# A change to a kernel

A Trainium2 kernel in raw Bass. Each change is traced through the code before it is run; then its result is given, and at the end why.

## The inputs

From the reference program:

~~~python
D_MODEL = 1024
BATCH = 1
SEQ = 256
DEPTH = 2
DEC_BATCH = 8
DEC_SEQ = 16
PAST_LEN = 512
CHUNK = 64
N_A = max(1, DEPTH // 2)
N_B = DEPTH - N_A
EPS = 1e-6
D_FF = 2816
PLE_DIM = 256
SSM_EXPAND = 2
D_INNER = SSM_EXPAND * D_MODEL
SSM_HEAD_DIM = 64
SSM_HEADS = D_INNER // SSM_HEAD_DIM
SSM_GROUPS = 4
SSM_HPG = SSM_HEADS // SSM_GROUPS
D_STATE = 128
CONV_W = 4
GN = SSM_GROUPS * D_STATE
CONV_DIM = D_INNER + 2 * GN
IN_A = D_INNER + CONV_DIM + SSM_HEADS
SSD_CHUNK = CHUNK
MLA_HEADS = 16
Q_LORA = 512
KV_LORA = 256
QK_NOPE = 64
QK_ROPE = 32
V_HEAD = 64
ROPE_BASE = 10000.0
ATTN_SCALE = (QK_NOPE + QK_ROPE) ** -0.5
Q_BLOCK = 128
kernel_name = 'yoco_ssd_mla_macaron_stream_step'
~~~

The reference program's inputs, by name, type and shape:

~~~text
x_prompt: float32 [1, 256, 1024]
x_sample: float32 [8, 16, 1024]
p_prompt: float32 [2, 1, 256, 256]
p_sample: float32 [2, 8, 16, 256]
state_conv: float32 [1, 8, 3, 3072]
state_ssm: float32 [1, 8, 32, 64, 128]
cache_kv_latent: float32 [8, 512, 256]
cache_k_rope: float32 [8, 512, 32]
ln_ffn1: float32 [2, 1024]
w1_gate: float32 [2, 1024, 2816]
w1_up: float32 [2, 1024, 2816]
w1_down: float32 [2, 2816, 1024]
ln_mix: float32 [2, 1024]
ln_ffn2: float32 [2, 1024]
w2_gate: float32 [2, 1024, 2816]
w2_up: float32 [2, 1024, 2816]
w2_down: float32 [2, 2816, 1024]
ln_ple: float32 [2, 1024]
w_ple_in: float32 [2, 256, 1024]
w_ple_gate: float32 [2, 1024, 1024]
a_in_proj: float32 [1, 1024, 5152]
a_conv_w: float32 [1, 4, 3072]
a_conv_b: float32 [1, 3072]
a_dt_bias: float32 [1, 32]
a_A_log: float32 [1, 32]
a_D: float32 [1, 32]
a_norm: float32 [1, 2048]
a_out_proj: float32 [1, 2048, 1024]
ln_kv: float32 [1024]
w_kv_a: float32 [1024, 288]
kv_norm: float32 [256]
kr_norm: float32 [32]
w_kv_b: float32 [256, 2048]
k_norm: float32 [64]
b_w_dq: float32 [1, 1024, 512]
b_q_norm: float32 [1, 512]
b_w_q_b: float32 [1, 512, 1536]
b_qn_nope: float32 [1, 64]
b_qn_rope: float32 [1, 32]
b_w_o: float32 [1, 1024, 1024]
~~~

## The kernel

This version passes the check below. Parts that the changes do not touch are left out, as marked.

~~~python
import concourse.bass as bass
from concourse import mybir
from contextlib import ExitStack
import numpy as np
F32 = mybir.dt.float32
F32R = mybir.dt.float32r
ALU = mybir.AluOpType
ACT = mybir.ActivationFunctionType
AX = mybir.AxisListType
P = 128
D_MODEL = 1024
SEQ, STREAMS, STEPS = 256, 8, 16
TOK = SEQ + STREAMS * STEPS
TT = TOK // P
KD = D_MODEL // P
# ... lines 16 to 19 left out
HEADS, HD, GROUPS, N = 32, 64, 4, 128
# ... lines 21 to 25 left out
KEYS = PAST + STEPS
MH, NOPE, ROPE, VH = 16, 64, 32, 64
QD = NOPE + ROPE
Q_LORA, KV_LORA = 512, 256
SCALE = (NOPE + ROPE) ** -0.5
EPS = 1e-6
SLOTS = 4
# ... lines 33 to 37 left out
BASE, WIDTH = {}, []
# ... lines 39 to 44 left out
NORMS = 8
# ... lines 46 to 57 left out
def build(nc, T):
    ctx = ExitStack()
    with ctx:
        def sb(name, shape, dt=F32, c=ctx):
            return c.enter_context(nc.sbuf_tensor(name, shape, dt))
        def sem(name):
            return ctx.enter_context(nc.semaphore(name))
        h = sb("h", [P, KD, TOK])
        xh = sb("xh", [P, KD, TOK], F32R)
        xl = sb("xl", [P, KD, TOK], F32R)
# ... lines 68 to 74 stand in the diff
        rstd = sb("rstd", [P, 2, TOK])
        sqt = sb("sqt", [P, TOK])
        sqacc = sb("sqacc", [P, 2, TOK])
        rows = sb("rows", [P, 2, TT])
        pair = [ctx.enter_context(nc.psum_tensor(f"pair{i}", [P, 2, 512], F32)) for i in range(4)]
        bank = [pair[i // 2][:, i % 2, :] for i in range(8)]
# ... lines 81 to 124 left out
            S = sb("S", [P, STREAMS, 512], F32, ssd)
# ... lines 126 to 137 left out
        with ExitStack() as mla:
            lowA = sb("lowA", [P, 4096], F32, mla)
            lowB = sb("lowB", [P, 4096], F32, mla)
            lowC = sb("lowC", [P, 2048], F32, mla)
# ... lines 142 to 145 left out
            wkh = sb("wkh", [P, 2, MH * NOPE], F32R, mla)
# ... lines 147 to 150 left out
            cTh = sb("cTh", [P, 2, 2, KEYS], F32R, mla)
# ... lines 152 to 155 left out
            rsc = sb("rsc", [P, TT, 8], F32, mla)
# ... lines 157 to 161 left out
            sq5 = sb("sq5", [P, 2, 512], F32, mla)
            rsn = sb("rsn", [P, MH], F32, mla)
            kn = sb("kn", [P, 2, 8 * QD], F32, mla)
            Pb = sb("Pb", [P, 2, 640], F32, mla)
            gq = sb("gq", [P, 3], F32, mla)
            sm = sb("sm", [P, 96], F32, mla)
# ... lines 168 to 182 left out
        q_sin = knf[:, 1408:1536].rearrange("p (h d) -> p h d", h=4)
        PT = rstd
        gr = sq5[:, 1, 480:512]
        rsT = std
        rsT2 = sqt
# ... lines 188 to 195 stand in the diff
        kraw = sq5[:, :, :].rearrange("p a c -> p (a c)")[0:3 * ROPE, 0:KEYS]
        def q_stack(b):
            return (xh if b < STREAMS // 2 else xl)[:, 2 * (b % 4):2 * (b % 4) + 2, SEQ:TOK]
        def k_stack(b):
            return wkh[0:3 * ROPE, b % 2, 0:KEYS]
# ... lines 201 to 203 left out
        blk = sem("blk")
# ... lines 205 to 215 left out
        xl_ready = sem("xl_ready")
# ... lines 217 to 274 left out
        rt_ps = sem("rt_ps")
        rows_ready = sem("rows_ready")
# ... lines 277 to 280 left out
        cT_ready = sem("cT_ready")
# ... lines 282 to 297 left out
        rs_ev = sem("rs_ev")
        rs_st = sem("rs_st")
        rk_ld = [sem(f"rk_ld{i}") for i in range(2)]
        s_added = sem("s_added")
# ... lines 302 to 308 stand in the diff
        q_sum = sem("q_sum")
        q_std = sem("q_std")
        gq_ready = sem("gq_ready")
        qb_evac = sem("qb_evac")
# ... lines 313 to 315 left out
        w_ld = sem("w_ld")
# ... lines 317 to 346 left out
        MIX, PI, PG, KV, DQ, QB, WO = (BASE[x] for x in ("mix", "pi0", "pg0", "kv", "dq", "qb", "wo"))
# ... lines 348 to 350 left out
        EX_BANK = (0, 1, 4, 5)
# ... lines 352 to 354 left out
        CRED = SLOTS
        IN_BANK = (6, 7, 1, 2, 6, 7, 6, 7, 6, 7)
# ... lines 357 to 376 left out
        def tiles(t, w=P):
            return slice(t * w, (t + 1) * w)
        def bc(ap, shape, axis):
            return ap.unsqueeze(axis).broadcast_to(shape)
# ... lines 381 to 396 left out
        def _(sp):
            sp.dma_start(h[:, 0:4, :], T["x"][:, 0:4, :]).then_inc(x_ld[0], 16)
            sp.dma_start(gains[:, :, :], T["gains"]).then_inc(x_ld[0], 16)
            sp.dma_start(raw[:, 0, :], T["stream"][0]).then_inc(raw_loaded[0], 16)
            sp.dma_start(h[:, 4:8, :], T["x"][:, 4:8, :]).then_inc(x_ld[1], 16)
            for r in range(1, SLOTS):
                sp.dma_start(raw[:, r, :], T["stream"][r]).then_inc(raw_loaded[r], 16)
# ... lines 404 to 440 left out
        def _(pool):
            c = [KD]
            def step(ins):
                c[0] += 1
                ins.then_inc(sq_step, 1)
                pool.wait_ge(sq_step, c[0])
# ... lines 447 to 456 left out
            pool.memset(ones[:, :], 1.0).then_inc(filled, 1)
            pool.memset(xp[:, :, :], 0.0).then_inc(filled, 1)
            pool.dma_start(ident[:, :], T["ident"]).then_inc(const_ld, 16)
            for t, name in ((cstate, "cstate"), (cw, "cw"), (dcol, "dcol"), (ang, "ang"), (mask, "mask"),
                            (same, "same"), (ind, "ind"), (par, "par"), (dts, "dts")):
                pool.dma_start(t[:], T[name]).then_inc(const_ld, 16)
# ... lines 463 to 469 left out
            pool.wait_ge(blk, CRED + MIX)
            pool.dma_start(S[:, :, :], T["ssm"][0]).then_inc(s_ld, 16)
            pool.memset(Cm[:, :, :], 0.0).then_inc(filled, 1)
            for g in range(GROUPS):
# ... lines 474 to 485 left out
                pool.dma_start(T["ssm_p"][g], S1[:, :]).then_inc(s1_store, 16)
# ... lines 487 to 493 left out
                pool.dma_start(T["ssm_s"][g], S[:, :, :]).then_inc(s_store, 16)
                if g < GROUPS - 1:
                    pool.wait_ge(s_store, 16 * (g + 1))
                    pool.dma_start(S[:, :, :], T["ssm"][g + 1]).then_inc(s_ld, 16)
            c[0] += KD
            pool.wait_ge(cout_ready, KC)
            pool.dma_start(T["conv"], cout[:, :, :]).then_inc(out_st, 16)
# ... lines 501 to 504 left out
            pool.dma_start(praw, T["p"][0]).then_inc(p_ld, 16)
            pool.dma_start(kvg, T["kvg"]).then_inc(p_ld, 16)
            pool.dma_start(cosr[:], T["cos"]).then_inc(p_ld, 16)
            pool.dma_start(sinr[:], T["sin"]).then_inc(p_ld, 16)
            pool.memset(krow[:, :, :], 0.0).then_inc(filled, 1)
            squares(3)
            squares(4)
            pool.wait_ge(kv_done, TT)
            pool.dma_start(T["kvl"], ckv[:, :, :]).then_inc(out_st, 16)
# ... lines 514 to 520 stand in the diff
            pool.dma_start(wv[:], T["wv"]).then_inc(w_ld, 16)
            pool.wait_ge(gq_ready, 2)
            for e in range(4 * TT):
                t, H2, x, qr = e % TT, ROPE // 2, q_rope(e), q_rows(e)[:, :, NOPE:QD]
                xs_ = q_sin
                pool.wait_ge(qb_evac, e + 1)
# ... lines 527 to 531 left out
                pool.tensor_tensor(qr[:, :, H2:ROPE], qr[:, :, H2:ROPE], xs_[:, :, 0:H2], ALU.add).then_inc(q_rows_ready, 1)
            pool.wait_ge(out_st, 16 * 3)
            pool.wait_ge(cT_ready, 1)
            pool.dma_start(mk, T["mk"]).then_inc(mask_ld, 16)
            pool.dma_start(kr_rows, krT[NOPE:QD, SEQ:TOK]).then_inc(rope_ld, 16)
            pool.memset(Pb[:, :, KEYS:640], 0.0).then_inc(filled, 1)
            for b in range(STREAMS):
                if b >= 2:
                    pool.wait_ge(past_ps, 8 * (b - 1))
                pool.dma_start(cTb[:, b % 2, :, 0:PAST], T["cacheT"][b]).then_inc(c_ld[b % 2], 16)
# ... lines 542 to 545 left out
                elif b == 3:
                    pool.wait_ge(stack_hi, 2)
                    for x in (xh, xl):
                        for r in range(2):
                            pool.dma_start(x[ROPE * r:ROPE * r + ROPE, :, SEQ:TOK], x[NOPE:QD, :, SEQ:TOK]).then_inc(rope_ld, 16)
            for x in range(0, MH, MH // 4):
                pool.wait_ge(qk_ps, x + MH // 4)
                pool.dma_start(wkT[0:QD, x:x + MH // 4], T["wkT"][:, x:x + MH // 4]).then_inc(wkT_ld, 16)
            def past_keys(b):
                if b < 2:
                    pool.wait_ge(past_ps, 8 * (STREAMS - 1 + b))
                    pool.dma_start(cTb[:, b, :, 0:PAST], T["cacheT"][b]).then_inc(c_ld[b], 16)
                else:
                    pool.wait_ge(qc_ps, 8)
                    pool.wait_ge(past_lo, STREAMS + b)
                    pool.dma_start(craw, T["cacheT"][b]).then_inc(c_ld[b % 2], 16)
            def past_rope(b):
# ... lines 563 to 566 left out
                pool.dma_start(kraw[:, 0:PAST], T["krcT"][b]).then_inc(rope_ld, 16)
# ... lines 568 to 587 left out
            pool.dma_start(praw, T["p"][1]).then_inc(p_ld, 16)
            squares(7)
            for k in range(KD):
                pool.wait_ge(h_new, 8 * NORMS + k + 1)
                pool.dma_start(T["y"][:, k, :], h[:, k, :]).then_inc(out_st, 16)
            pool.wait_ge(out_st, 16 * (3 + KD))
        @block.scalar
        def _(act):
            A = nc.scalar.activation
            c = [0]
            def step(ins):
                c[0] += 1
                ins.then_inc(act_chain, 1)
                act.wait_ge(act_chain, c[0])
            def hi_split(n, i=0):
                if n >= NBLK:
                    return
                r = n % SLOTS
                act.wait_ge(raw_loaded[r], i * 16 + 16 * (n // SLOTS + 1))
                act.wait_ge(blk, i * SLOTS + (n + 1))
                w = WIDTH[n]
                A(whi[:, r, 0:w], raw[:, r, 0:w], ACT.Copy).then_inc(hi_ready, 1)
            def norm_std(m):
                act.preload_act_table(ACT.Sqrt)
                act.wait_ge(ms_ready, m + (m < 5))
                A(std[:, :], bank[NORM_BANK[m]][:, 0:TOK], ACT.Sqrt, bias=EPS, scale=1.0 / D_MODEL).then_inc(std_ready, 1)
# ... lines 614 to 684 left out
            def in_proj(g, b):
# ... lines 686 to 691 left out
                if b < 6:
# ... lines 693 to 695 left out
                    A(cy[:, s, 0:CW], xp[:, s, 0:CW], ACT.Identity, bias=cw[:, ch, CONV_W:CONV_W + 1],
                      scale=cw[:, ch, 0:1]).then_inc(c0_ready, 1)
# ... lines 698 to 810 left out
            A(rows[:, 0, :], bank[5][:, 0:TT], ACT.Sqrt, bias=EPS, scale=1.0 / D_INNER).then_inc(y_std, 1)
            hi_split(n + 3)
            act.wait_ge(y_sum_ps, 2)
            A(rstd[:, 0, :], bank[5][:, 0:TOK], ACT.Copy).then_inc(y_std, 1)
# ... lines 815 to 832 left out
            act.wait_ge(blk, CRED + PG + KD)
# ... lines 834 to 838 left out
            def token_std(m, x):
                act.wait_ge(rt_ps, x + 1)
                A(rows[:, x, :], bank[4][:, 0:TT], ACT.Sqrt, bias=EPS, scale=1.0 / D_MODEL).then_inc(row_std, 1)
            token_std(4, 0)
            norm_std(4)
            for t in range(TT):
                act.wait_ge(kvr_ready, t + 1)
                A(sq5[:, 0, 0:256], kvr[:, t, 0:256], ACT.Square, accum_out=rsc[:, t, 0:1])
                step(A(sq5[:, 0, 256:288], kvr[:, t, 256:288], ACT.Square, accum_out=rsc[:, t, 1:2]))
                A(rsc[:, t, 2:3], rsc[:, t, 0:1], ACT.Sqrt, bias=EPS, scale=1.0 / KV_LORA)
                A(rsc[:, t, 3:4], rsc[:, t, 1:2], ACT.Sqrt, bias=EPS, scale=1.0 / ROPE).then_inc(kv_std, 1)
            gate_up(2)
            act.wait_ge(cT_ps, 1)
            for k in range(2):
# ... lines 853 to 878 stand in the diff
                src = bank[6 + e % 2][0:QD, :].rearrange("p (h t) -> p h t", h=4)
                if t < 2:
                    A(Qp[0:QD, 4 * cg:4 * cg + 4, tiles(t)], src, ACT.Copy, scale=gq[0:QD, 2:3]).then_inc(q_kept, 1)
                else:
                    A(Qs[0:QD, :, 4 * cg:4 * cg + 4, :],
                      bank[6 + e % 2][0:QD, :].rearrange("p (h b q) -> p b h q", h=4, q=STEPS),
                      ACT.Copy, scale=gq[0:QD, 2:3]).then_inc(q_kept, 1)
            act.wait_ge(gq_ready, 1)
            for cg in range(4):
# ... lines 888 to 893 stand in the diff
                        q_square(0)
                    if t < 2:
                        q_square(e + 1)
                    o = 24 * (e % 2)
                    act.wait_ge(q_sum, e + 1)
                    A(sm[:, o + 8:o + 12], sm[:, o:o + 4], ACT.Sqrt, bias=EPS, scale=1.0 / NOPE)
                    A(sm[:, o + 12:o + 16], sm[:, o + 4:o + 8], ACT.Sqrt, bias=EPS, scale=1.0 / ROPE).then_inc(q_std, 1)
# ... lines 901 to 904 left out
            def key_square(w):
# ... lines 906 to 909 left out
                A(sq5[:, w % 2, :], bank[EX_BANK[w % 4]][:, :], ACT.Square).then_inc(key_sq, 1)
# ... lines 911 to 920 left out
            for w in range(ITEMS):
                if w + 1 < ITEMS:
                    key_square(w + 1)
                o = 48 + 24 * (w % 2)
                act.wait_ge(key_sum, w + 1)
# ... lines 926 to 932 stand in the diff
                act.wait_ge(vp_ps, v + 1)
                A(Vp[:, v // 2, 512 * (v % 2):512 * (v % 2) + 512], bank[6 + v % 2][:, :], ACT.Copy).then_inc(vp_ev, 1)
            def past_split(b):
                act.wait_ge(c_ld[b % 2], 16 * (b // 2 + 1))
                A(cTh[:, b % 2, :, 0:PAST], cTb[:, b % 2, :, 0:PAST], ACT.Copy).then_inc(past_hi, 1)
            def past_square(w):
# ... lines 939 to 943 left out
                A(kn[:, w % 2, 0:512], bank[w % 2][:, :], ACT.Square).then_inc(past_sq, 1)
            def p_exp(x):
# ... lines 946 to 948 left out
                A(Pb[:, s, 128:384], Pb[:, s, 128:384], ACT.Exp, bias=sm[:, o + 3:o + 4], scale=SCALE,
                  accum_out=sm[:, o + 5:o + 6]).then_inc(p_exp_ready, 1)
# ... lines 951 to 955 left out
            def p_turned(x):
                act.wait_ge(pt_ps, x + 1)
                A(PT[:, x % 2, :], bank[2 if x % 2 else 6][:, 0:384], ACT.Copy).then_inc(pt_ev, 1)
# ... lines 959 to 962 left out
            def keys_split(b):
# ... lines 964 to 968 left out
                A(cTh[:, s, :, PAST:KEYS], cT[:, :, SEQ + STEPS * b:SEQ + STEPS * b + STEPS], ACT.Copy).then_inc(past_hi, 1)
            value_evac(3)
            past_split(1)
            for y in range(MH // 2):
# ... lines 973 to 976 left out
                if y == 0:
                    A(rsT2[0:MH, P:2 * P], bank[2][0:MH, 384:512], ACT.Copy).then_inc(rs_ev, 1)
# ... lines 979 to 984 left out
                else:
# ... lines 986 to 988 left out
                    A(rsT2[0:6 * MH, 0:P], bank[2][0:6 * MH, 3 * P:4 * P], ACT.Copy).then_inc(rs_ev, 1)
                past_square(8 * y + 5)
                act.wait_ge(po_ps, 2 * y + 2)
                A(xh[:, y, 0:SEQ], bank[7 if y % 2 else 3][:, 0:SEQ], ACT.Copy).then_inc(oh_ready, 1)
# ... lines 993 to 995 left out
                if y in (1, 2):
                    z = (xh, xl)[y - 1]
                    act.wait_ge(q_kept, 12)
                    A(z[NOPE:QD, :, SEQ:TOK], Qs[NOPE:QD, 4 * y - 4:4 * y, :, :].rearrange("p b h q -> p (b h q)").rearrange(
                        "p (k c) -> p k c", k=KD), ACT.Copy).then_inc(stack_hi, 1)
                past_square(8 * y + 7)
                if y == MH // 2 - 2:
                    act.wait_ge(past_sum, 48)
                    A(ksq[:, :, 0:6], ksq[:, :, 0:6], ACT.Sqrt, bias=EPS, scale=1.0 / NOPE).then_inc(past_std, 1)
            def rope_split(b):
# ... lines 1006 to 1008 left out
                A(k_stack(b), kraw, ACT.Copy).then_inc(stack_hi, 1)
            act.wait_ge(past_sum, 8 * STREAMS)
            A(ksq[:, :, 6:8], ksq[:, :, 6:8], ACT.Sqrt, bias=EPS, scale=1.0 / NOPE).then_inc(past_std, 1)
# ... lines 1012 to 1020 left out
            def s_exp(u):
                s, o = u % 2, 64 + 8 * (u % 2)
                act.wait_ge(s_max_ready, u + 1)
                A(Pb[:, s, 0:KEYS], Pb[:, s, 0:KEYS], ACT.Exp, bias=sm[:, o + 2:o + 3], scale=SCALE,
                  accum_out=sm[:, o + 4:o + 5]).then_inc(s_exp_ready, 1)
# ... lines 1026 to 1076 left out
        def _(dve):
            V = nc.vector
            c = [0]
            def step(ins):
                c[0] += 1
                ins.then_inc(dve_chain, 1)
                dve.wait_ge(dve_chain, c[0])
            def lo_split(n, i=0):
                if n >= NBLK:
                    return
                r, w = n % SLOTS, WIDTH[n]
                dve.wait_ge(hi_ready, i * SLOTS + (n + 1))
                V.tensor_tensor(wlo[:, r, 0:w], raw[:, r, 0:w], whi[:, r, 0:w].bitcast(F32),
                                ALU.subtract).then_inc(lo_ready, 1)
# ... lines 1091 to 1185 left out
            def evac(g, b):
                n, s = in_block(g, b), b % 2
                dve.wait_ge(blk, CRED + n + 1)
                src = bank[IN_BANK[b]]
# ... lines 1190 to 1328 left out
            def residual(b):
# ... lines 1330 to 1332 left out
                if b < 3:
                    dve.wait_ge(f_evac, 8 * (GROUPS - 1) + 2 * b + 2)
                    src = facc[:, two, :]
                else:
                    dve.wait_ge(blk, CRED + out_block(GROUPS - 1, b) + 1)
                    src = f_pair(GROUPS - 1, b)
# ... lines 1339 to 1403 left out
            V.tensor_tensor(std[:, :].rearrange("p (t l) -> p t l", t=TT), bc(ident[:, :], (P, TT, P), 1),
                            bc(rows[:, 0, :], (P, TT, P), 2), ALU.mult).then_inc(y_rstd, 1)
# ... lines 1406 to 1443 left out
            def token_rows(x):
                dve.wait_ge(row_std, x + 1)
                V.reciprocal(rows[:, x, :], rows[:, x, :]).then_inc(rows_ready, 1)
                dve.wait_ge(rows_ready, x + 1)
            token_rows(0)
            dve.wait_ge(blk, CRED + KV + 3)
# ... lines 1450 to 1455 left out
            for t in range(TT):
# ... lines 1457 to 1461 left out
                step(V.scalar_tensor_tensor(out=x, in0=kvr[:, t, 256:288], scalar=rsc[:, t, 5:6], in1=kvg[:, 256:288],
                                            op0=ALU.mult, op1=ALU.mult))
                kr = krow[:, t, NOPE:QD]
                V.tensor_tensor(krot[:, t, 1, :], x, sinr[:, t, :], ALU.mult)
                step(V.tensor_tensor(kr, x, cosr[:, t, :], ALU.mult))
                V.tensor_tensor(kr[:, 0:H2], kr[:, 0:H2], krot[:, t, 1, H2:ROPE], ALU.subtract)
# ... lines 1468 to 1490 stand in the diff
                v = sq5[:, e % 2, 0:384].rearrange("p (h d) -> p h d", h=4)
                V.reduce_sum(sm[:, o:o + 4], v[:, :, 0:NOPE], axis=AX.X)
                V.reduce_sum(sm[:, o + 4:o + 8], v[:, :, NOPE:QD], axis=AX.X).then_inc(q_sum, 1)
            for cg in range(4):
# ... lines 1495 to 1500 stand in the diff
                    if e == 0:
                        q_sums(0)
                    if t < 2:
                        q_sums(e + 1)
                    dve.wait_ge(q_std, e + 1)
                    step(V.reciprocal(sm[:, o + 16:o + 24], sm[:, o + 8:o + 16]))
                    if e >= 3:
                        dve.wait_ge(q_turn_ps, e - 2)
                    if e >= 2:
# ... lines 1510 to 1518 stand in the diff
                o = 48 + 24 * (w % 2)
                dve.wait_ge(key_sq, w + 1)
                V.reduce_sum(sm[:, o:o + 8], sq5[:, w % 2, :].rearrange("p (h d) -> p h d", h=8), axis=AX.X).then_inc(key_sum, 1)
            key_sums(0)
            for w in range(ITEMS):
# ... lines 1524 to 1527 left out
                if w >= 4:
                    V.reciprocal(rsn[:, 8 * (w - 4):8 * (w - 4) + 8], sm[:, o + 8:o + 16]).then_inc(key_rows_ready, 1)
# ... lines 1530 to 1535 left out
                src = bank[EX_BANK[w % 4]][:, :].rearrange("p (h d) -> p h d", h=8)
                kv_ = kn[:, w % 2, :].rearrange("p (h d) -> p h d", h=8)
                V.tensor_copy(kv_[:, :, NOPE:QD], bc(krow[:, w // 2, NOPE:QD], (P, 8, ROPE), 1))
                V.tensor_tensor(kv_[:, :, 0:NOPE], src, bc(sm[:, o + 16:o + 24], (P, 8, NOPE), 2), ALU.mult).then_inc(key_rows_ready, 1)
            def key_weights(k):
                dve.wait_ge(wk_hi, k + 1)
                V.tensor_tensor(wkl[:, k, :], wk[:, k, :], wkh[:, k, :].bitcast(F32), ALU.subtract).then_inc(wk_lo, 1)
            def past_split(b):
                dve.wait_ge(past_hi, b + 1)
                V.tensor_tensor(cTl[:, b % 2, :, 0:PAST], cTb[:, b % 2, :, 0:PAST], cTh[:, b % 2, :, 0:PAST].bitcast(F32),
                                ALU.subtract).then_inc(past_lo, 1)
            def past_sums(w):
                b, st, g = w // 8, w // 2 % 4, w % 2
                dve.wait_ge(past_sq, w + 1)
                V.reduce_sum(ksq[:, st, b, 8 * g:8 * g + 8], kn[:, w % 2, 0:512].rearrange("p (h d) -> p h d", h=8),
                             axis=AX.X).then_inc(past_sum, 1)
            def p_max(x):
# ... lines 1553 to 1556 left out
                V.tensor_tensor(Pb[:, s, 0:384], bank[4 + s][:, 0:384], mk, ALU.add).then_inc(p_masked, 1)
# ... lines 1558 to 1560 left out
                V.tensor_scalar(sm[:, o + 2:o + 4], sm[:, o:o + 2], -SCALE, None, ALU.mult).then_inc(p_max_ready, 1)
# ... lines 1562 to 1565 left out
            def p_norm(x):
# ... lines 1567 to 1570 left out
                V.tensor_scalar(Pb[:, s, 128:384], Pb[:, s, 128:384], sm[:, o + 7:o + 8], None, ALU.mult).then_inc(p_ready, 1)
# ... lines 1572 to 1576 left out
            def keys_split(b):
# ... lines 1578 to 1582 left out
                V.tensor_tensor(cTl[:, s, :, PAST:KEYS], cT[:, :, new], cTh[:, s, :, PAST:KEYS].bitcast(F32),
                                ALU.subtract).then_inc(past_lo, 1)
            past_split(1)
            for y in range(MH // 2):
                more = y + 1 < MH // 2
                for i in range(8):
# ... lines 1589 to 1595 left out
                    if i == 5:
# ... lines 1597 to 1599 left out
                        V.tensor_tensor(xl[:, y, 0:SEQ], bank[7 if y % 2 else 3][:, 0:SEQ], xh[:, y, 0:SEQ].bitcast(F32),
                                        ALU.subtract).then_inc(ol_ready, 1)
# ... lines 1602 to 1605 left out
                    if y in (3, 4) and i == 0:
                        z, b0 = ((xh, 0), (xl, 4))[y - 3]
                        dve.wait_ge(rope_ld, 80)
                        V.tensor_tensor(z[NOPE:QD, :, SEQ:TOK],
                                        Qs[NOPE:QD, b0:b0 + 4, :, :].rearrange("p b h q -> p (b h q)").rearrange(
                                            "p (k c) -> p k c", k=KD), z[NOPE:QD, :, SEQ:TOK].bitcast(F32),
                                        ALU.subtract).then_inc(stack_lo, 1)
# ... lines 1613 to 1684 left out
        def _(pe):
            M = nc.tensor.matmul
            def product(out, r, k0, k1, mh_, ml_, first, last):
                for k in range(k0, k1):
                    ws = slice(k * P, (k + 1) * P)
                    M(out, whi[:, r, ws], mh_(k), start=first and k == k0, stop=False)
                    M(out, whi[:, r, ws], ml_(k), start=False, stop=False)
                    ins = M(out, wlo[:, r, ws], mh_(k), start=False, stop=last and k == k1 - 1)
                return ins
            def row_product(out, r, w0, w, xh_, xl_, first, last):
                M(out, xh_, whi[:, r, w0:w0 + w], start=first, stop=False)
                M(out, xh_, wlo[:, r, w0:w0 + w], start=False, stop=False)
                return M(out, xl_, whi[:, r, w0:w0 + w], start=False, stop=last)
            def weights(n, i=0):
                pe.wait_ge(lo_ready, i * SLOTS + (n + 1))
# ... lines 1700 to 1702 left out
            X = (lambda k: xh[:, k, :], lambda k: xl[:, k, :])
# ... lines 1704 to 1839 left out
            def first_states(g):
                pe.wait_ge(xw_ready, 3 * g + 1)
                M(bank[4][:, :], Brow[:, 0, :], xw[:, 0, :], start=True, stop=True).then_inc(state_ps, 1)
# ... lines 1843 to 1851 left out
                M(bank[5][:, :], Brow[:, 1, :], xw[:, 1, :], start=True, stop=True).then_inc(state_ps, 1)
            def old_state(g):
                pe.wait_ge(s1_ready, 2 * g + 1)
                M(bank[4][:, :], BC[:, 1, tiles(1)], S1[:, :], start=True, stop=True).then_inc(y_old_ps, 1)
# ... lines 1856 to 1929 left out
            M(bank[5][:, 0:TOK], ones[:, :], std[:, :], start=True, stop=True).then_inc(y_sum_ps, 1)
            pe.wait_ge(y_std, 2)
            sample_states(GROUPS - 1, 1)
            out_proj(GROUPS - 1, 1)
            out_proj(GROUPS - 1, 2)
            out_proj(GROUPS - 1, 3)
            pe.wait_ge(f_evac, 8 * GROUPS - 3)
# ... lines 1937 to 1947 stand in the diff
            for b in range(3):
                weights(KV + b)
                for kk in range(WIDTH[KV + b] // 288):
                    pe.wait_ge(kxl_ready, k + 1)
                    for t in range(TT):
                        ins = row_product(bank[KV_BANK[t]][:, 0:288], (KV + b) % SLOTS, 288 * kk, 288, kxh[:, k, tiles(t)],
# ... lines 1954 to 1960 stand in the diff
            for t in range(TT):
                for k in range(2):
                    nc.tensor.transpose(bank[5 + k][:, tiles(t)], ckv[:, t, tiles(k)], ident[:, :])
# ... lines 1964 to 1988 stand in the diff
                    pe.wait_ge(q_kept, e - 1)
                for hh in range(4):
                    ins = nc.tensor.transpose(bank[6 + e % 2][0:QD, tiles(hh)], q_rows(e)[:, hh, :], ident[:, :])
                ins.then_inc(q_turn_ps, 1)
            for cg in range(4):
                if cg >= 2:
                    pe.wait_ge(qb_evac, 3 * (cg - 1))
                for b in range(2):
                    n = QB + 2 * cg + b
                    weights(n)
                    for kk in range(2):
                        k = 2 * b + kk
# ... lines 2001 to 2010 stand in the diff
                        q_transpose(3 * cg - 2)
            q_transpose(8)
            def expand(w):
                t, g = divmod(w, 2)
                if w >= 4:
                    pe.wait_ge(key_rows_ready, w - 3)
# ... lines 2017 to 2023 stand in the diff
            for e in range(9, 12):
                q_transpose(e)
            pe.wait_ge(qb_evac, 12)
            expand(2)
# ... lines 2028 to 2044 left out
            def p_scores(x):
# ... lines 2046 to 2049 left out
                M(out[:, 128:384], Qp[0:QD, x, 128:256], Kp[0:QD, x, 0:256], start=True, stop=True).then_inc(qk_ps, 1)
# ... lines 2051 to 2078 left out
            for y in range(MH // 2):
# ... lines 2080 to 2084 left out
                if y == 0:
                    nc.tensor.transpose(bank[2][0:MH, 384:512], rsn[:, :], ident[:, :]).then_inc(rs_turn_ps, 1)
# ... lines 2087 to 2190 left out
            for b in range(6):
# ... lines 2192 to 2198 left out
                ins.then_inc(blk, 1)
# ... lines 2200 to 2202 left out
            for k in range(KD):
                for b in (6, 7):
                    ins = product(bank[2 + b % 4][:, 0:TOK], (WO + b) % SLOTS, k, k + 1, *X, k == 0, k == KD - 1)
                    if b == 6 and k == KD - 1:
                        ins.then_inc(blk, 1)
                if k < KD - 1:
                    ins.then_inc(wo_ps, 1)
            ins.then_inc(blk, 1)
# ... lines 2211 to 2213 left out
def tile_blocks(w, cols=P):
    k, m = w.shape
    return w.reshape(k // P, P, m // cols, cols).transpose(2, 1, 0, 3).reshape(m // cols, P, -1)
def kernel(**inp):
    import concourse.bacc as bacc
    from concourse.bass_utils import run_bass_kernel_spmd
    A = {k: np.asarray(v) for k, v in inp.items()}
    f32 = np.float32
    stream = np.zeros((NBLK, P, 1024), f32)
    def put(stage, blocks, first=0):
        b0 = BASE[stage] + first
        for j, w in enumerate(blocks):
            stream[b0 + j, :, :w.shape[-1]] = w
# ... lines 2227 to 2237 left out
    for g in range(GROUPS):
# ... lines 2239 to 2242 left out
        for b in range(4):
            put("mix", o[b:b + 1], 1 + MIX_ORDER.index(("out", g, b)))
    for l in range(2):
        o = tile_blocks(A["w_ple_in"][l])
        put(f"pi{l}", o.reshape(2, 4, P, 256).transpose(0, 2, 1, 3).reshape(2, P, 1024))
        put(f"pg{l}", tile_blocks(A["w_ple_gate"][l]))
    def row_blocks(w, per):
# ... lines 2250 to 2256 stand in the diff
    def feat(x):
        return np.ascontiguousarray(x.reshape(x.shape[0], -1, P).transpose(2, 1, 0))
    def both(a, b):
        return np.concatenate([a.reshape(SEQ, -1), b.reshape(TOK - SEQ, -1)])
    def col(v):
        return v.reshape(-1, P).T
    def every(v):
        return np.ascontiguousarray(np.broadcast_to(v, (P,) + v.shape))
# ... lines 2265 to 2271 stand in the diff
    arr["cw"] = np.concatenate([A["a_conv_w"][0], A["a_conv_b"]], 0).reshape(CONV_W + 1, KC, P).transpose(2, 1, 0)
    arr["dcol"] = col(np.repeat(A["a_D"][0], HD))
    arr["ang"] = col(A["a_norm"][0])
    row, cl = np.arange(P)[:, None], np.arange(P)[None, :]
    tri, blk16 = (row <= cl), (row // STEPS == cl // STEPS)
    arr["mask"] = np.stack([tri, tri, tri & blk16], 1).astype(f32)
    arr["same"] = blk16.astype(f32)
    arr["ind"] = (row // STEPS == np.arange(STREAMS)[None, :]).astype(f32)
    arr["par"] = (row // STEPS % 2 == np.arange(2)[None, :]).astype(f32)
    arr["dts"] = every(np.stack([A["a_dt_bias"][0], A["a_A_log"][0]], 0))
    arr["ssm"] = A["state_ssm"][0].reshape(STREAMS, GROUPS, 512, N).transpose(1, 3, 0, 2)
    arr["kvg"] = every(np.concatenate([A["kv_norm"], A["kr_norm"]]))
    inv = f32(10000.0) ** (-np.arange(ROPE // 2, dtype=f32) / f32(ROPE // 2))
    pos = np.concatenate([np.arange(SEQ), np.tile(PAST + np.arange(STEPS), STREAMS)]).astype(f32)
# ... lines 2286 to 2292 stand in the diff
    wkv = A["w_kv_b"].reshape(2, P, MH, NOPE + VH)
    arr["wk"] = wkv[..., :NOPE].transpose(1, 0, 2, 3).reshape(P, 2, -1)
    arr["wv"] = wkv[..., NOPE:].transpose(1, 0, 2, 3).reshape(P, 2, -1)
    arr["wkT"] = np.zeros((QD, MH, KV_LORA), f32)
    arr["wkT"][:NOPE] = A["w_kv_b"].reshape(KV_LORA, MH, NOPE + VH)[..., :NOPE].transpose(2, 1, 0)
# ... lines 2298 to 2302 left out
    arr["krcT"] = np.tile(A["cache_k_rope"].transpose(0, 2, 1), (1, 3, 1))
# ... lines 2304 to 2306 left out
    T = {}
    sent = {}
    for name, a in arr.items():
        sent[f"in_{name}"] = np.ascontiguousarray(a)
        T[name] = nc.dram_tensor(f"in_{name}", a.shape, F32, kind="ExternalInput").ap()
    for name, shape in outs.items():
        T[name] = nc.dram_tensor(f"out_{name}", shape, F32, kind="ExternalOutput").ap()
# ... lines 2314 to 2327 left out
    return tuple(np.ascontiguousarray(o) for o in outs_)
~~~

## The check

Each version is built for the chip and then run in the instruction-level simulator with its race detector on. The run must end, and the outputs must be finite and agree with the reference within bounds. A version can fail by a data race, a semaphore race, a deadlock, NaN or inf, wrong values, a read of memory that it has not written, or a refusal by the build. The simulator fills memory that was never written with NaN and refuses most reads of bytes that still belong to an earlier tile.

## Change 1, to the kernel above

~~~diff
--- before.py
+++ after.py
@@ -68,7 +68,7 @@
         raw = sb("raw", [P, SLOTS, 1024])
         whi = sb("whi", [P, SLOTS, 1024], F32R)
         wlo = sb("wlo", [P, SLOTS, 1024], F32R)
-        gains = sb("gains", [P, NORMS + 1, KD])
+        gains = sb("gains", [P, NORMS + 2, KD])
         ident = sb("ident", [P, P])
         ones = sb("ones", [P, P])
         std = sb("std", [P, TOK])
@@ -188,8 +188,9 @@
         ksq = sqacc[:, :, :].rearrange("p a t -> p (a t)")[:, 0:STREAMS * 4 * MH].rearrange(
             "p (s b h) -> p s b h", b=STREAMS, s=4)
         vnew = ckv[:, 0:2, :]
-        cqr = lowC[:, 0:TT * Q_LORA].rearrange("p (t c) -> p t c", t=TT)
-        qgr = Pb[:, 0, 0:Q_LORA]
+        cqs = lowC[:, 0:4 * TOK].rearrange("p (j t) -> p j t", j=4)
+        cqh = cTh[:, :, :, :].rearrange("p a k t -> p (a k t)")[:, 0:4 * TOK].rearrange("p (j t) -> p j t", j=4)
+        cql = wkh[:, :, :].rearrange("p k c -> p (k c)")[:, 0:4 * TOK].rearrange("p (j t) -> p j t", j=4)
         mk = ckv[:, 0:2, :].rearrange("p a c -> p (a c)")[:, 0:TOK]
         praw = cTb[:, 0, :, 0:TOK]
         kvg = kn[:, 0, 0:KV_LORA + ROPE]
@@ -302,7 +303,7 @@
         cq_ready = sem("cq_ready")
         cq_std = sem("cq_std")
         cqn_ready = sem("cqn_ready")
-        cq_turn_ps = sem("cq_turn_ps")
+        cq_ms = sem("cq_ms")
         cq_hi = sem("cq_hi")
         cq_lo = sem("cq_lo")
         q_sq = sem("q_sq")
@@ -514,7 +515,6 @@
             pool.dma_start(T["kr"], krow[:, :, NOPE:QD]).then_inc(out_st, 16)
             squares(5)
             pool.wait_ge(blk, CRED + DQ)
-            pool.dma_start(qgr, T["qgr"]).then_inc(w_ld, 16)
             pool.dma_start(gr, T["gr"]).then_inc(w_ld, 16)
             pool.dma_start(gq[:, 0:2], T["gq"]).then_inc(w_ld, 16)
             pool.dma_start(wk[:], T["wk"]).then_inc(w_ld, 16)
@@ -853,26 +853,18 @@
                 A(cT[:, k, :], bank[5 + k][:, 0:TOK], ACT.Copy)
             A(krT[0:QD, :], bank[4][0:QD, 0:TOK], ACT.Copy).then_inc(cT_ready, 1)
             down(2, 5)
-            for b in range(4):
-                hi_split(DQ + b + 3)
-            token_std(5, 1)
-            act.wait_ge(rows_ready, 2)
-            for t in range(TT):
-                if t < TT - 1:
-                    act.wait_ge(cq_ready, t + 1)
-                else:
-                    act.wait_ge(blk, CRED + DQ + 4)
-                step(A(sq5[:, 0, :], bank[t][:, :], ACT.Square, scale=rows[:, 1, t:t + 1], accum_out=rsc[:, t, 0:1]))
-                A(rsc[:, t, 2:3], rsc[:, t, 0:1], ACT.Sqrt, bias=EPS, scale=1.0 / Q_LORA).then_inc(cq_std, 1)
-            act.wait_ge(cq_turn_ps, 1)
-            for k in range(4):
-                A(xh[:, k, :], bank[4 + k][:, 0:TOK], ACT.Copy).then_inc(cq_hi, 1)
+            for j in range(4):
+                hi_split(DQ + j + 3)
+                act.wait_ge(blk, CRED + DQ + j + 1)
+                A(cqs[:, j, :], bank[4 + j][:, 0:TOK], ACT.Square)
+                A(cqh[:, j, :], bank[4 + j][:, 0:TOK], ACT.Copy, scale=gains[:, NORMS + 1, j:j + 1]).then_inc(cq_hi, 1)
             def q_square(e):
                 cg, t = divmod(e, TT)
                 act.wait_ge(blk, CRED + QB + 2 * cg + 2)
                 if e >= 2:
                     act.wait_ge(q_sum, e - 1)
-                A(sq5[:, e % 2, 0:384], bank[3 * (cg % 2) + t][:, 0:384], ACT.Square).then_inc(q_sq, 1)
+                A(sq5[:, e % 2, 0:384], bank[3 * (cg % 2) + t][:, 0:384], ACT.Square,
+                  scale=rows[:, 0, t:t + 1]).then_inc(q_sq, 1)
             def q_evac(e):
                 cg, t = divmod(e, TT)
                 act.wait_ge(q_turn_ps, e + 1)
@@ -888,6 +880,10 @@
                 for b in range(2):
                     if QB + 2 * cg + b + 3 < WO:
                         hi_split(QB + 2 * cg + b + 3)
+                    if cg == 0 and b == 0:
+                        act.wait_ge(cq_ms, 1)
+                        A(rows[:, 0, :], rows[:, 1, :], ACT.Sqrt).then_inc(cq_std, 1)
+                        act.wait_ge(cqn_ready, 1)
                 for t in range(TT):
                     e = 3 * cg + t
                     if e == 0:
@@ -926,7 +922,7 @@
                 A(sm[:, o + 8:o + 16], sm[:, o:o + 8], ACT.Sqrt, bias=EPS, scale=1.0 / NOPE).then_inc(key_std, 1)
                 if 1 <= w <= 4:
                     key_evac(w - 1)
-            act.wait_ge(w_ld, 16 * 5)
+            act.wait_ge(w_ld, 16 * 4)
             def key_weights(k):
                 A(wkh[:, k, :], wk[:, k, :], ACT.Copy).then_inc(wk_hi, 1)
             def value_evac(v):
@@ -1468,23 +1464,22 @@
                 V.tensor_tensor(kr[:, H2:ROPE], kr[:, H2:ROPE], krot[:, t, 1, 0:H2], ALU.add).then_inc(kv_done, 1)
             gate_up(2, 4)
             down(2, 5)
-            for b in range(4):
-                lo_split(DQ + b + 3)
-            token_rows(1)
-            dve.wait_ge(w_ld, 16 * 5)
-            for t in range(TT):
-                dve.wait_ge(cq_std, t + 1)
-                step(V.reciprocal(rsc[:, t, 4:5], rsc[:, t, 2:3]))
-                step(V.tensor_tensor(rsc[:, t, 4:5], rsc[:, t, 4:5], rows[:, 1, t:t + 1], ALU.mult))
-                V.scalar_tensor_tensor(out=cqr[:, t, :], in0=bank[t][:, :], scalar=rsc[:, t, 4:5], in1=qgr,
-                                       op0=ALU.mult, op1=ALU.mult).then_inc(cqn_ready, 1)
+            for j in range(4):
+                lo_split(DQ + j + 3)
+                dve.wait_ge(cq_hi, j + 1)
+                V.scalar_tensor_tensor(out=cql[:, j, :], in0=bank[4 + j][:, 0:TOK], scalar=gains[:, NORMS + 1, j:j + 1],
+                                       in1=cqh[:, j, :].bitcast(F32), op0=ALU.mult, op1=ALU.subtract).then_inc(cq_lo, 1)
+                if j:
+                    ins = V.tensor_tensor(cqs[:, 0, :], cqs[:, 0, :], cqs[:, j, :], ALU.add)
+                    if j < 3:
+                        step(ins)
+                    else:
+                        ins.then_inc(cq_ready, 1)
+            dve.wait_ge(w_ld, 16 * 4)
             V.tensor_tensor(gq[:, 2:3], gq[:, 0:1], gq[:, 1:2], ALU.mult).then_inc(gq_ready, 1)
             V.tensor_tensor(cosr[:], cosr[:], bc(gr, (P, TT, ROPE), 1), ALU.mult)
             V.tensor_tensor(sinr[:], sinr[:], bc(gr, (P, TT, ROPE), 1), ALU.mult).then_inc(gq_ready, 1)
             dve.wait_ge(gq_ready, 2)
-            for k in range(4):
-                dve.wait_ge(cq_hi, k + 1)
-                V.tensor_tensor(xl[:, k, :], bank[4 + k][:, 0:TOK], xh[:, k, :].bitcast(F32), ALU.subtract).then_inc(cq_lo, 1)
             def q_sums(e):
                 o = 24 * (e % 2)
                 dve.wait_ge(q_sq, e + 1)
@@ -1495,6 +1490,14 @@
                 for b in range(2):
                     if QB + 2 * cg + b + 3 < WO:
                         lo_split(QB + 2 * cg + b + 3)
+                    if cg == 0 and b == 0:
+                        dve.wait_ge(rt_ps, 2)
+                        step(V.tensor_scalar(rows[:, 1, :], bank[7][:, 0:TT], EPS / D_MODEL, EPS * EPS, ALU.mult, ALU.add))
+                        V.scalar_tensor_tensor(out=rows[:, 1, :], in0=bank[7][:, TT:2 * TT], scalar=1.0 / Q_LORA,
+                                               in1=rows[:, 1, :], op0=ALU.mult, op1=ALU.add).then_inc(cq_ms, 1)
+                        dve.wait_ge(cq_std, 1)
+                        V.reciprocal(rows[:, 0, :], rows[:, 0, :]).then_inc(cqn_ready, 1)
+                        dve.wait_ge(cqn_ready, 1)
                 for t in range(TT):
                     e, s = 3 * cg + t, (3 * cg + t) % 2
                     o = 24 * s
@@ -1510,9 +1513,11 @@
                         dve.wait_ge(q_rows_ready, e - 1)
                     src = bank[3 * (cg % 2) + t][:, 0:384].rearrange("p (h d) -> p h d", h=4)
                     q, x = q_rows(e), q_rope(e)
-                    V.tensor_tensor(x, src[:, :, NOPE:QD], bc(sm[:, o + 20:o + 24], (P, 4, ROPE), 2), ALU.mult)
-                    V.tensor_tensor(q[:, :, 0:NOPE], src[:, :, 0:NOPE], bc(sm[:, o + 16:o + 20], (P, 4, NOPE), 2),
-                                    ALU.mult).then_inc(qb_evac, 1)
+                    V.scalar_tensor_tensor(out=x, in0=src[:, :, NOPE:QD], scalar=rows[:, 0, t:t + 1],
+                                           in1=bc(sm[:, o + 20:o + 24], (P, 4, ROPE), 2), op0=ALU.mult, op1=ALU.mult)
+                    V.scalar_tensor_tensor(out=q[:, :, 0:NOPE], in0=src[:, :, 0:NOPE], scalar=rows[:, 0, t:t + 1],
+                                           in1=bc(sm[:, o + 16:o + 20], (P, 4, NOPE), 2), op0=ALU.mult,
+                                           op1=ALU.mult).then_inc(qb_evac, 1)
                     if t == 2 and e + 1 < 12:
                         q_sums(e + 1)
             def key_sums(w):
@@ -1937,11 +1942,11 @@
             gate_up(1, 2)
             down(1, 3)
             ple_pe(0, 3)
-            def token_rows(m):
+            def token_rows(m, out):
                 pe.wait_ge(sq_done, m + 1)
                 for t in range(TT):
-                    ins = M(bank[4][:, t:t + 1], sqacc[:, m % 2, tiles(t)], ones[:, 0:1], start=True, stop=True)
-                ins.then_inc(rt_ps, 1)
+                    ins = M(out[:, t:t + 1], sqacc[:, m % 2, tiles(t)], ones[:, 0:1], start=True, stop=True)
+                return ins
             pe.wait_ge(pin_ready, 8)
             pe.wait_ge(pg_evac, 5)
             k = 0
@@ -1954,7 +1959,7 @@
                                           kxl[:, k, tiles(t)], k == 0, k == KD - 1)
                     k += 1
                 ins.then_inc(blk, 1)
-            token_rows(4)
+            token_rows(4, bank[4]).then_inc(rt_ps, 1)
             norm_sum(4)
             gate_up(2, 4)
             pe.wait_ge(kv_done, TT)
@@ -1964,25 +1969,20 @@
                 ins = nc.tensor.transpose(bank[4][0:QD, tiles(t)], krow[:, t, :], ident[:, :])
             ins.then_inc(cT_ps, 1)
             down(2, 5)
-            for b in range(4):
-                weights(DQ + b)
-                pe.wait_ge(xl_ready, 40 + 2 * b + 2)
+            pe.wait_ge(cT_ready, 1)
+            for j in range(4):
+                weights(DQ + j)
+                for k in range(KD):
+                    if j == 0:
+                        pe.wait_ge(xl_ready, 40 + k + 1)
+                    ins = product(bank[4 + j][:, 0:TOK], (DQ + j) % SLOTS, k, k + 1, *X, k == 0, k == KD - 1)
+                ins.then_inc(blk, 1)
+            def compressed_rows():
+                pe.wait_ge(cq_ready, 1)
+                token_rows(5, bank[7])
                 for t in range(TT):
-                    for kk in range(2):
-                        k = 2 * b + kk
-                        ins = row_product(bank[t][:, :], (DQ + b) % SLOTS, 512 * kk, 512, xh[:, k, tiles(t)],
-                                          xl[:, k, tiles(t)], k == 0, k == KD - 1)
-                    if b == 3 and t < TT - 1:
-                        ins.then_inc(cq_ready, 1)
-                ins.then_inc(blk, 1)
-                if b == 2:
-                    pe.wait_ge(cT_ready, 1)
-                    token_rows(5)
-            for t in range(TT):
-                pe.wait_ge(cqn_ready, t + 1)
-                for k in range(4):
-                    ins = nc.tensor.transpose(bank[4 + k][:, tiles(t)], cqr[:, t, tiles(k)], ident[:, :])
-            ins.then_inc(cq_turn_ps, 1)
+                    ins = M(bank[7][:, TT + t:TT + t + 1], cqs[:, 0, tiles(t)], ones[:, 0:1], start=True, stop=True)
+                ins.then_inc(rt_ps, 1)
             def q_transpose(e):
                 pe.wait_ge(q_rows_ready, e + 1)
                 if e >= 2:
@@ -2001,10 +2001,12 @@
                         if cg == 0:
                             pe.wait_ge(cq_lo, k + 1)
                         for t in range(TT):
-                            ins = row_product(bank[3 * (cg % 2) + t][:, 0:384], n % SLOTS, 384 * kk, 384, xh[:, k, tiles(t)],
-                                              xl[:, k, tiles(t)], k == 0, k == 3)
+                            ins = row_product(bank[3 * (cg % 2) + t][:, 0:384], n % SLOTS, 384 * kk, 384, cqh[:, k, tiles(t)],
+                                              cql[:, k, tiles(t)], k == 0, k == 3)
                     ins.then_inc(blk, 1)
-                    if b == 0 and cg >= 2:
+                    if b == 0 and cg == 0:
+                        compressed_rows()
+                    elif b == 0 and cg >= 2:
                         q_transpose(3 * cg - 4)
                     elif b == 1 and cg:
                         q_transpose(3 * cg - 3)
@@ -2017,7 +2019,7 @@
                 for k in range(2):
                     ins = M(bank[EX_BANK[w % 4]][:, :], cT[:, k, tiles(t)], wk[:, k, 512 * g:512 * g + 512], start=k == 0, stop=k == 1)
                 ins.then_inc(ex_ps, 1)
-            pe.wait_ge(w_ld, 16 * 5)
+            pe.wait_ge(w_ld, 16 * 4)
             pe.wait_ge(qb_evac, 9)
             expand(0)
             expand(1)
@@ -2250,7 +2252,7 @@
         k = w.reshape(KD if w.shape[0] == D_MODEL else w.shape[0] // P, P, -1)
         return [k[i:i + per].transpose(1, 0, 2).reshape(P, -1) for i in range(0, k.shape[0], per)]
     put("kv", row_blocks(A["w_kv_a"], 3))
-    put("dq", row_blocks(A["b_w_dq"][0], 2))
+    put("dq", tile_blocks(A["b_w_dq"][0]))
     for cg in range(4):
         put("qb", row_blocks(np.ascontiguousarray(A["b_w_q_b"][0][:, 384 * cg:384 * cg + 384]), 2), 2 * cg)
     put("wo", tile_blocks(A["b_w_o"][0]))
@@ -2265,7 +2267,7 @@
     arr = {"stream": stream, "x": feat(both(A["x_prompt"], A["x_sample"]))}
     arr["p"] = np.stack([feat(both(A["p_prompt"][l], A["p_sample"][l])) for l in range(2)])
     norm_gains = [A["ln_ffn1"][0], A["ln_mix"][0], A["ln_ffn2"][0], A["ln_ple"][0], A["ln_ffn1"][1], A["ln_mix"][1],
-                  A["ln_ffn2"][1], A["ln_ple"][1], A["ln_kv"]]
+                  A["ln_ffn2"][1], A["ln_ple"][1], A["ln_kv"], np.concatenate([A["b_q_norm"][0], np.ones(D_MODEL - Q_LORA, f32)])]
     arr["gains"] = np.stack([col(v) for v in norm_gains], 1)
     arr["ident"] = np.eye(P, dtype=f32)
     arr["cstate"] = A["state_conv"][0].reshape(STREAMS, 3, KC, P).transpose(3, 2, 0, 1).reshape(P, KC, STREAMS * 3)
@@ -2286,7 +2288,6 @@
     ang_ = pos[:, None] * inv[None, :]
     arr["cos"] = np.tile(np.cos(ang_).astype(f32), 2).reshape(TT, P, -1).transpose(1, 0, 2)
     arr["sin"] = np.tile(np.sin(ang_).astype(f32), 2).reshape(TT, P, -1).transpose(1, 0, 2)
-    arr["qgr"] = every(A["b_q_norm"][0])
     arr["gr"] = every(A["b_qn_rope"][0])
     pad = np.ones(P - NOPE, f32)
     arr["gq"] = np.stack([np.concatenate([A["b_qn_nope"][0], pad]), np.concatenate([A["k_norm"], pad])], 1)
~~~

### Trace

1. The hunks, in order.
   - `gains` grows to `[P, 10, KD]`.
   - `cqr` and `qgr` go. `cqs` (lowC), `cqh` (cTh, F32R) and `cql` (wkh, F32R) come in, 1536 columns each.
   - `cq_turn_ps` goes, `cq_ms` comes.
   - Pool drops the `qgr` load, so `w_ld` waits fall from 80 to 64.
   - ACT: dq is evacuated feature-major from banks 4-7; the row root uses `rows`; `q_square` gains a scale.
   - DVE: `cql`, the sum of `cqs`, the row statistic from bank 7, and a scaled q evacuation.
   - PE: `token_rows(m, out)`, dq through `product` into banks 4-7, `compressed_rows`, and QB from `cqh`/`cql`.
   - Host: dq packed by `tile_blocks`, a tenth gain row, `qgr` dropped.

2. Sizes. `4 * TOK` = 1536. lowC has 2048 columns, cTh has 2*2*528 = 2112 and wkh has 2*1024 = 2048, so all views fit. `norm_gains` has 10 entries of 8 columns, because b_q_norm (512) is padded with 512 ones. `arr["gains"]` is [128, 10, 8] and matches the tile. Growth is 32 bytes per partition.

3. Weights. `tile_blocks` of the 1024x512 matrix gives 4 blocks of 8*128 = 1024 columns. The old packing was 2*512 = 1024 in 4 blocks, so WIDTH and the ring hold. `product` takes slice k as the stationary operand and x(k) [128, 384] as the moving one, so bank 4+j holds features 128j..128j+127 by token. Gain column j at partition p is feature 128j+p, which matches.

4. Is the algebra right? With m = sum h²/D and c the unscaled product, true cq is c/sqrt(m+eps). Its RMS norm is c/sqrt(mean c² + eps*m + eps²). DVE forms `sum h² * EPS/D_MODEL + EPS*EPS`, then adds `sum c² / Q_LORA`. ACT takes the root with no further eps, and DVE the reciprocal. `cqs` is squared before the gain, as it must be. The q rows are scaled by this factor in the squares and again in the evacuation, so the head norm keeps its eps exactly. This closes.

5. Banks in dq. Banks 4, 5 and 6 held the ckv and krow transposes. `pe.wait_ge(cT_ready, 1)` precedes j=0, and ACT raises it on the last of the three copies. Could bank 4 at k=0 still hold a `down(2, 5)` result, with only `xl_ready` 41 reached? The banks of `down` are left out. The old text issued `down` after the transposes into 4-6 and waited on `cT_ready` only later, which points away from those banks without proving it. Bank 7 at j=3 comes after `xl_ready` 48.

6. Evacuation, j=0: ACT waits for `CRED + DQ + 1`, squares bank 4 into cqs[0], and copies with gain into cqh[0], raising cq_hi to 1. DVE waits for cq_hi 1 and writes cql[0]. At j=1 DVE adds cqs[1] into cqs[0] behind `step`; j=2 is the same; j=3 raises `cq_ready`. ACT is strict FIFO by the Trainium skill's PSUM page, so cq_hi follows the square. Same-engine read-after-write on cqs[0] is covered, since `step` waits at j=1 and j=2 before the next add. ACT and DVE never overlap on a bank here: DVE touches 4+j only after ACT's second read, and PE is on another bank.

7. PE after QB block 0: `cq_ready` 1 lies behind DVE's read of bank 7 at j=3, which itself waited for cq_hi 4. So both readers are done before `token_rows(5, bank[7])` overwrites the bank. Six single-matmul groups, each with start, go to columns 0-5. The PSUM page says a start clears bits and not data, so earlier columns remain. rt_ps goes from 1 to 2, and DVE waits for 2. `sqacc[:, 1]` holds `squares(5)`, done before Pool's DQ wait, and is guarded by `sq_done` 6. The printed overwriters (`ksq`, `squares(7)`) come in the attention phase or later.

8. Cycle check at cg=0, b=0. ACT waits cq_ms; DVE waits rt_ps 2; PE needs weights QB+0 (= DQ+4), which are split at j=1, plus cq_lo 2 and cq_ready 1. DVE also waits w_ld 64 beforehand; Pool issues exactly four loads (gr, gq, wk, wv) after `CRED + DQ`. `hi_split(QB+3)` needs only the DQ blocks. ACT then waits cqn_ready 1 from DVE, whose `lo_split(QB+3)` input ACT had already issued. No cycle appears.

9. `rows`. The `tensor_scalar` is followed by `step`, the second op raises cq_ms, and ACT writes rows[0] after it. Old DVE reads of rows[0] for kv precede cq_ms in DVE order. The reciprocal raises cqn_ready, and both ACT and DVE wait for 1 before any `rows[:, 0, t:t+1]` scalar. A stale pointer scalar, the hazard the Vector page warns of, is thus excluded.

10. Operands. Each `scalar_tensor_tensor` has one PSUM tensor input (bank) and one SBUF input (cqh, rows or a broadcast of sm), which respects the one-PSUM-input rule. ACT `Copy` with a pointer scale is the form of `q_evac`. The matmul pairs stay F32R with F32R, or F32 with F32 for cqs and ones.

11. QB reuse. cg=0 waits cq_lo 1..4 over k, so banks 4 and 5 are free at cg=1 (banks 3-5), and bank 6 at q_transpose(0). Bank 7 is next written by q_transpose(1), which waits q_rows_ready 2, reached through qb_evac 2, after DVE's bank 7 reads.

12. Are cqh and cql overwritten while QB still reads them? `key_weights` writes wkh and `past_split` writes cTh, both on ACT after `q_square(9)`, which waits `CRED + QB + 8`, all QB blocks. The left-out aliases in lines 168-187 (where `q_rows` lives) cannot be checked. lowC's earlier users: ACT writes cqs[0] only after DQ block 0, hence after xl_ready 48.

13. Removed waits. `cq_std` and `cqn_ready` now count to 1 and their printed waits ask for 1. `rows_ready` stays at 1 with only the wait for 1 left. `cq_turn_ps` has no printed user. The Pb load vanishes with its only reader.

14. Weighing. No fault follows from the printed lines. The riskiest new access is the write of bank 7 by `compressed_rows`, closed by `pe.wait_ge(cq_ready, 1)`. What remains is the unseen bank use of `down` and the aliases of cTh and wkh. The forecast is a pass.

Verdict before the run: it passes the check (chance of passing: 82 in 100).

### Result

The version passed the check. It also gave the right result on a Trainium2 chip.

## Why change 1 passed

A near version failed with a data race:

~~~text
PsumBankConflict: PSUM bank conflict (core 0): DVE READ(pair2) and the earlier Activation READ(pair2) both use PSUM bank 4, partitions 0-31, and nothing orders them: the earlier instruction is Activation instruction #833 and engine DVE is only synchronized with Activation instructions through #832.
Prior Instruction I-2161 : ACT Activation out=[dt.float32@lowC_set:[[2048, 128], [1, 384]]] in=[dt.float32@pair2_set:[[1024, 128], [1, 384]], 0, 1, 0] func=ActivationFunctionType.Square  update:S[cq_sq]++1
[cut]
~~~

From that version to this one:

~~~diff
--- before.py
+++ after.py
@@ -304,5 +304,4 @@
         cq_std = sem("cq_std")
         cqn_ready = sem("cqn_ready")
-        cq_sq = sem("cq_sq")
         cq_ms = sem("cq_ms")
         cq_hi = sem("cq_hi")
@@ -858,6 +857,6 @@
                 hi_split(DQ + j + 3)
                 act.wait_ge(blk, CRED + DQ + j + 1)
+                A(cqs[:, j, :], bank[4 + j][:, 0:TOK], ACT.Square)
                 A(cqh[:, j, :], bank[4 + j][:, 0:TOK], ACT.Copy, scale=gains[:, NORMS + 1, j:j + 1]).then_inc(cq_hi, 1)
-                A(cqs[:, j, :], bank[4 + j][:, 0:TOK], ACT.Square).then_inc(cq_sq, 1)
             def q_square(e):
                 cg, t = divmod(e, TT)
@@ -1472,5 +1471,4 @@
                                        in1=cqh[:, j, :].bitcast(F32), op0=ALU.mult, op1=ALU.subtract).then_inc(cq_lo, 1)
                 if j:
-                    dve.wait_ge(cq_sq, j + 1)
                     ins = V.tensor_tensor(cqs[:, 0, :], cqs[:, 0, :], cqs[:, j, :], ALU.add)
                     if j < 3:
~~~

The easiest place to break is the evacuation of banks 4 to 7, where ACT reads each bank twice and DVE reads it once. ACT issues `A(cqs[:, j, :], bank[4 + j][:, 0:TOK], ACT.Square)` first. The `Copy` into `cqh` follows and carries `.then_inc(cq_hi, 1)`. DVE's `dve.wait_ge(cq_hi, j + 1)` therefore stands behind both ACT reads, and it also covers the `cqs` data that the add uses.

The near version issued the `Copy` first, so `cq_hi` rose with the `Square` still to come. Its `dve.wait_ge(cq_sq, j + 1)` stood only before the add, after DVE had read the bank. The message names ACT #833, a `Square` reading pair2 into lowC, against a DVE read of bank 4. DVE was synchronized only through #832, likely the `Copy`. The DVE instruction is not printed; it is likely the `cql` subtraction at j = 0.

The deciding rule is in the message and in the Trainium skill's PSUM page: two engines on one bank and quadrant collide, and a ScalarE read with a VectorE read counts.

Bank 7's later reuse is held by `pe.wait_ge(cq_ready, 1)`, which comes after DVE's last read of it in the dq evacuation. The near version was not run on a chip in what is printed.

The trace in hindsight. Step 6 decided it: it placed DVE's bank read after "ACT's second read", the very order the near version lacked. Step 14 gave first place to bank 7 instead, but step 6 had already closed the risk that the near run exposed.

Step 12 is false in "left-out aliases in lines 168-187": the left-out run ends at 182, and the aliases from `q_sin` to `rsT2` are printed.

Step 5 inferred the banks of `down` from the old order, and step 12 rested on unseen definitions of `q_rows` and other aliases. The passing check settles both for the simulator, and the separate chip run gave the right result.

To carry over. When one engine reads a PSUM bank twice and another engine reads it on a semaphore, check that the increment sits on the last of the two reads or on a later compute instruction of that engine, and that the wait stands before the other engine's bank read rather than before its later use of the result.
